# A change to a kernel

A Trainium2 kernel in raw Bass. Each change is traced through the code before it is run; then its result is given, and at the end why.

## The inputs

From the reference program:

~~~python
D_MODEL = 1024
BATCH = 1
SEQ = 1024
DEPTH = 1
GRID_W = 64
CTX_LEN = 256
RET_HEADS = 4
RET_DV = D_MODEL // (2 * RET_HEADS)
RET_DK = RET_DV // 2
HG_HEADS = 4
HG_DV = D_MODEL // (2 * HG_HEADS)
HG_DK = HG_DV
RET_QK_W = RET_HEADS * RET_DK
RET_V_W = RET_HEADS * RET_DV
HG_K_W = HG_HEADS * HG_DK
HG_V_W = HG_HEADS * HG_DV
PROJ_WIDTHS = (RET_QK_W, RET_QK_W, RET_V_W, RET_V_W, HG_K_W, HG_K_W, HG_K_W, HG_V_W, HG_V_W)
PROJ_W = sum(PROJ_WIDTHS)
CHUNK = 64
ROPE_BASE = 10000.0
EPS = 1e-6
N_EXPERTS = 32
TOP_K = 4
D_FF = D_MODEL
SWIGLU_LIMIT = 7.0
SWIGLU_ALPHA = 1.702
MOE_BLOCK = 128
kernel_name = "hybrid_retention_hgrn2_moe_dit"
_drawn_inputs = setup_inputs
def setup_inputs(seed: int = 0) -> dict:
    key = jax.random.key(seed)
    ks = jax.random.split(key, 20)
    f32 = jnp.float32
    sd = D_MODEL ** -0.5
    nrm = lambda k, s: jax.random.normal(k, s, f32)
    return {
        "x": nrm(ks[0], (BATCH, SEQ, D_MODEL)),
        "c": nrm(ks[1], (BATCH, D_MODEL)),
        "ctx": nrm(ks[2], (BATCH, CTX_LEN, D_MODEL)),
        "c_ctx": nrm(ks[3], (D_MODEL,)),
        "w_ada": nrm(ks[4], (DEPTH, D_MODEL, 6 * D_MODEL)) * sd,
        "b_ada": nrm(ks[5], (DEPTH, 6 * D_MODEL)) * 0.02,
        "norm_mix_w": 1.0 + 0.02 * nrm(ks[6], (DEPTH, D_MODEL)),
        "norm_ffn_w": 1.0 + 0.02 * nrm(ks[7], (DEPTH, D_MODEL)),
        "w_in": nrm(ks[8], (DEPTH, D_MODEL, PROJ_W)) * sd,
        "w_out": nrm(ks[9], (DEPTH, D_MODEL, D_MODEL)) * sd,
        "hg_lb": nrm(ks[10], (DEPTH + 1, 2, HG_K_W)) * 0.5,
        "hg_norm_w": 1.0 + 0.02 * nrm(ks[11], (DEPTH, HG_DV)),
        "router_w": nrm(ks[12], (DEPTH, D_MODEL, N_EXPERTS)) * sd,
        "router_b": nrm(ks[13], (DEPTH, N_EXPERTS)) * 0.01,
        "w1": nrm(ks[14], (DEPTH, N_EXPERTS, D_MODEL, 2 * D_FF)) * sd,
        "b1": nrm(ks[15], (DEPTH, N_EXPERTS, 2 * D_FF)) * 0.02,
        "w2": nrm(ks[16], (DEPTH, N_EXPERTS, D_FF, D_MODEL)) * (D_FF ** -0.5),
        "b2": nrm(ks[17], (DEPTH, N_EXPERTS, D_MODEL)) * 0.02,
        "norm_final_w": 1.0 + 0.02 * nrm(ks[18], (D_MODEL,)),
    }
def setup_inputs(seed=0):
    import zlib
    import numpy as np
    out = dict(_drawn_inputs(seed))
    spreads = {}
    factors = {'hg_lb': 2.714,
     'hg_norm_w': 2.982,
     'router_b': 2.855,
     'b1': 6.587,
     'b2': 8.0,
     'norm_final_w': 2.874}
    for name, (base, spread) in spreads.items():
        noise = np.random.default_rng([zlib.crc32(name.encode()), seed]).standard_normal(out[name].shape)
        drawn = base * np.exp(spread * noise) if base else spread * noise
        out[name] = jnp.asarray(drawn.astype(out[name].dtype))
    for name, factor in factors.items():
        out[name] = (out[name] * factor).astype(out[name].dtype)
    return out
~~~

## The kernel

This version passes the check below. Parts that the changes do not touch are left out, as marked.

~~~python
from contextlib import ExitStack
import numpy as np
import concourse.bass as bass
from concourse import mybir
F32 = mybir.dt.float32
F32R = mybir.dt.float32r
U32 = mybir.dt.uint32
I32 = mybir.dt.int32
ALU = mybir.AluOpType
ACT = mybir.ActivationFunctionType
AX = mybir.AxisListType
P = 128
D = 1024
KT = D // P
CTX, SEQ = 256, 1024
CT, LT = CTX // P, SEQ // P
NT = CT + LT
# ... lines 18 to 22 left out
NE = 32
# ... lines 24 to 29 left out
SLOTS = 4
WSLOT = 2048
# ... lines 32 to 34 left out
def constants():
    p = np.arange(P)
    f = np.float32
    out = {"ident": np.eye(P, dtype=f)}
# ... lines 39 to 57 left out
    out["earlier"] = (s < q).astype(f)
# ... lines 59 to 75 left out
    def wait(self, n=None):
# ... lines 77 to 100 left out
def modulate(nc, m, dram, keep):
    with ExitStack() as ctx:
        t = Machine(nc, ctx)
        xt = t.sb("xt", [P, NT, D])
        acc = t.sb("acc", [P, 4 * D])
        rows = t.sb("rows", [48, P])
        cols = t.sb("cols", [P, 48])
        sc = t.sb("sc", [P, 2, KT])
        scs = t.sb("scs", [P, 2, KT])
        square = t.sb("square", [P, D])
        ms = t.sb("ms", [P, NT])
        rstd = t.sb("rstd", [P, NT])
# ... lines 113 to 116 left out
        arow = t.sb("arow", [1, 4 * D])
        tp = [t.ps(f"tp{i}") for i in range(4)]
        pa = t.ps("pa")
        pr = [t.ps(f"pr{i}") for i in range(2)]
        x_in = [t.sem(f"x_in{i}") for i in range(NT)]
        c_in = t.sem("c_in")
        acc_in = t.sem("acc_in")
        zeroed = t.sem("zeroed")
        squared = t.sem("squared")
        ms_ready = t.sem("ms_ready")
        root_ready = t.sem("root_ready")
        normed = t.sem("normed")
        turned = t.sem("turned")
# ... lines 130 to 134 left out
        ada_cols = t.sem("ada_cols")
        dve = t.sem("mod_dve")
        acc_done = t.sem("acc_done")
        row_summed = t.sem("row_summed")
        row_ready = t.sem("row_ready")
        row_out = t.sem("row_out")
        lb_part = t.sem("lb_part")
# ... lines 142 to 147 stand in the diff
        def _(sp):
            sp.dma_start(dram["lists"], dram["empty_lists"]).then_inc(keep["emptied"], 16)
            sp.dma_start(dram["sum"][SEQ:, :], dram["spare_rows"]).then_inc(keep["emptied"], 16)
            sp.dma_start(ident[:], dram["ident"]).then_inc(keep["const_in"], 16)
            sp.dma_start(rows[0:16, :], dram["b_ada"][0, 0:2 * D].rearrange("(r p) -> r p", p=P)).then_inc(c_in, 16)
            sp.dma_start(rows[16:24, :], dram["norm_mix_w"][0].rearrange("(r p) -> r p", p=P)).then_inc(c_in, 16)
            sp.dma_start(rows[24:40, :], dram["hg_lb"].rearrange("a b (r p) -> (a b r) p", p=P)).then_inc(c_in, 16)
            sp.dma_start(sc[:, 0, :], dram["c"][0].rearrange("(p k) -> p k", k=KT)).then_inc(c_in, 16)
            sp.dma_start(sc[:, 1, :], dram["c_ctx"].rearrange("(p k) -> p k", k=KT)).then_inc(c_in, 16)
            sp.wait_ge(zeroed, 1)
            sp.dma_start(acc[0:1, :], dram["b_ada"][0:1, 2 * D:]).then_inc(acc_in, 16)
            for i in range(NT):
                src = dram["ctx"][0] if i < CT else dram["x"][0]
# ... lines 161 to 168 stand in the diff
            sp.wait_ge(row_ready, 8)
            sp.dma_start(dram["ada_rows"], arow[:]).then_inc(row_out, 16)
            sp.wait_ge(row_out, 16)
        @block.scalar
        def _(act):
            act.wait_ge(c_in, 80)
            act.activation(scs[:], sc[:], ACT.Sigmoid).then_inc(silu_part, 1)
# ... lines 176 to 178 left out
            for i in range(NT):
                act.wait_ge(x_in[i], 16)
                if i:
                    act.wait_ge(squared, i)
                act.activation(square[:], xt[:, i, :], ACT.Square, accum_out=ms[:, i:i + 1]).then_inc(squared, 1)
            act.wait_ge(ms_ready, 1)
            act.activation(rstd[:], ms[:], ACT.Sqrt).then_inc(root_ready, 1)
            for i in range(NT):
                for b in range(2):
# ... lines 188 to 193 stand in the diff
            v.memset(acc[:], 0.0).then_inc(zeroed, 1)
            v.memset(ones[:], 1.0).then_inc(zeroed, 1)
            v.wait_ge(silu_part, 1)
            v.tensor_tensor(sc[:], sc[:], scs[:], ALU.mult).then_inc(s_ready, 1)
            v.wait_ge(cols_turned, 1)
            v.tensor_copy(cols[:, 0:40], pa[:, 64:104]).then_inc(cols_ready, 1)
# ... lines 200 to 202 left out
            v.tensor_scalar(oml[:], lb[:], -1.0, 1.0, ALU.mult, ALU.add).then_inc(keep["lb_ready"], 1)
            v.wait_ge(squared, NT)
            v.tensor_scalar(ms[:], ms[:], 1.0 / D, EPS, ALU.mult, ALU.add).then_inc(ms_ready, 1)
            v.wait_ge(root_ready, 1)
# ... lines 207 to 212 stand in the diff
            c.link(v.tensor_tensor(bcol[:], pv[:, 0:8, :], bias[:, 0:8].unsqueeze(2).to_broadcast((P, 8, 2)), ALU.add))
            c.link(v.tensor_tensor(acol[:], pv[:, 8:16, :], bias[:, 8:16].unsqueeze(2).to_broadcast((P, 8, 2)), ALU.add))
            c.link(v.tensor_scalar(acol[:], acol[:], 1.0, None, ALU.add))
            c.link(v.tensor_tensor(acol[:], acol[:], cols[:, 16:24].unsqueeze(2).to_broadcast((P, 8, 2)), ALU.mult))
            v.wait_ge(evacuated, 2 * NT)
# ... lines 218 to 234 stand in the diff
            pe.wait_ge(c_in, 80)
# ... lines 236 to 249 stand in the diff
                    if n >= 4:
                        pe.wait_ge(evacuated, n - 3)
# ... lines 252 to 260 stand in the diff
                pe.matmul(pr[j % 2][0:1, :], ones[:], acc[:, j * 512:(j + 1) * 512], start=True, stop=True).then_inc(row_summed, 1)
def project(pe, out, uT, tile, w, cols):
    for k in range(KT):
        mm = pe.matmul(out, uT[:, k, tile * P:(tile + 1) * P], w[:, k, cols], start=(k == 0), stop=(k == KT - 1))
    return mm
def retention(nc, m, dram, keep):
    with ExitStack() as ctx:
        t = Machine(nc, ctx)
        vqk = t.sb("r_vqk", [P, NT, 256])
# ... lines 270 to 273 left out
        kd = t.sb("r_kd", [P, NT, P])
# ... lines 275 to 301 left out
        turned, qT_ready, kT_ready, qdT_ready = t.sem("r_turned"), t.sem("r_qT_ready"), t.sem("r_kT_ready"), t.sem("r_qdT_ready")
        s_done, st_ready = t.sem("r_s_done"), t.sem("r_st_ready")
        o_done, squared, ms_ready, root_ready, o_ready, o_out = (t.sem("r_" + x) for x in ("o_done", "squared", "ms_ready", "root_ready", "o_ready", "o_out"))
        slots, landed, released = keep["slots"], keep["landed"], keep["released"]
        uT, ident = keep["uT"], keep["ident"]
        w0 = slots[0][:].rearrange("p (k n) -> p k n", k=KT)
        w1 = slots[1][:].rearrange("p (k n) -> p k n", k=KT)
        base = 3 * KT // SLOTS
        win = dram["w_in"][0].rearrange("(k p) n -> p k n", p=P)
# ... lines 311 to 316 left out
        def _(sp):
            sp.wait_ge(released[0], base)
            sp.wait_ge(released[1], base)
            sp.dma_start(cos[:].rearrange("p a b -> p (a b)"), dram["cos"]).then_inc(trig_in, 16)
            sp.dma_start(sin[:].rearrange("p a b -> p (a b)"), dram["sin"]).then_inc(trig_in, 16)
            with sp.Fori(0, HEADS) as h:
# ... lines 323 to 326 left out
                sp.dma_start(w0[:, :, 0:128], win[:, :, bass.ds(at_v, P)]).then_inc(landed[0], 16)
                sp.dma_start(w0[:, :, 128:192], win[:, :, bass.ds(at_q, RDK)]).then_inc(landed[0], 16)
                sp.dma_start(w0[:, :, 192:256], win[:, :, bass.ds(at_k, RDK)]).then_inc(landed[0], 16)
                sp.wait_ge(g_done, h * 2)
                alone(sp, s_passed)
                sp.dma_start(w1[:, :, 0:128], win[:, :, bass.ds(at_g, P)]).then_inc(landed[1], 16)
# ... lines 333 to 341 left out
        def _(pe):
            pe.wait_ge(keep["u_ready"], 2 * KT)
            with pe.Fori(0, HEADS) as h:
                pe.wait_ge(landed[0], h * 48 + (L0 + 48))
                pe.wait_ge(gate_ready, h * 2)
                for g in range(NT // 2):
                    if g >= 2:
                        pe.wait_ge(vqk_ready, h * 5 + (g - 1))
                    for i in range(2):
                        mm = project(pe, pj[g % 2][:, i * 256:(i + 1) * 256], uT, 2 * g + i, w0, slice(0, 256))
                    mm.then_inc(vqk_done, 1)
                pe.wait_ge(landed[1], h * 16 + (L1 + 16))
                for g in range(2):
                    pe.wait_ge(vqk_ready, h * 5 + (4 + g))
                    for i in range(4):
                        mm = project(pe, pj[(g + 1) % 2][:, i * P:(i + 1) * P], uT, CT + 4 * g + i, w1, slice(0, 128))
                    mm.then_inc(g_done, 1)
                for n in range(4):
# ... lines 360 to 367 left out
                    for i in range(4):
                        tt = pe.transpose(tb[n % 2][:, i * P:(i + 1) * P], src[:, 4 * (n % 2) + i, :], ident[:])
                    tt.then_inc(turned, 1)
                pe.wait_ge(decayed, h + 1)
                pe.wait_ge(o_ready, h * LT)
                for g in range(3):
                    for i in range(4 if g < 2 else 2):
                        mm = pe.matmul(pu[g][:, i * P:(i + 1) * P], kd[:, 4 * g + i, :], vqk[:, 4 * g + i, 0:P], start=True, stop=True)
                    mm.then_inc(u_done, 1)
                pe.wait_ge(dve, h * DVE_STEPS + STATES_AT)
                for g in range(2):
                    pe.wait_ge(qT_ready, h * 2 + (g + 1))
                    pe.wait_ge(kT_ready, h * 2 + (g + 1))
                    for i in range(4):
                        mm = pe.matmul(pu[g][:, i * P:(i + 1) * P], kT[:, 4 * g + i, :], qT[:, 4 * g + i, :], start=True, stop=True)
                    mm.then_inc(s_done, 1)
                for g in range(2):
                    pe.wait_ge(qdT_ready, h * 2 + (g + 1))
                    pe.wait_ge(st_ready, h * 2 + (g + 1))
                    for i in range(4):
                        j = 4 * g + i
                        pe.matmul(po[g][:, i * P:(i + 1) * P], st[:, j, :], vqk[:, CT + j, 0:P], start=True, stop=False)
                        mm = pe.matmul(po[g][:, i * P:(i + 1) * P], qdT[:, j, :], state[:, j, :], start=False, stop=True)
                    mm.then_inc(o_done, 1)
        @block.scalar
        def _(act):
            with act.Fori(0, HEADS) as h:
                act.wait_ge(o_done, h * 2)
                for g in range(NT // 2):
                    act.wait_ge(vqk_done, h * 5 + (g + 1))
                    act.activation(vqk[:, 2 * g:2 * g + 2, :], pj[g % 2][:].rearrange("p (i n) -> p i n", i=2), ACT.Copy).then_inc(vqk_ready, 1)
# ... lines 399 to 401 left out
                for g in range(2):
                    act.wait_ge(turned, h * 4 + (g + 1))
                    act.activation(qT[:, 4 * g:4 * g + 4, :], tb[g][0:RDK, :].rearrange("p (i n) -> p i n", i=4), ACT.Copy).then_inc(qT_ready, 1)
                for g in range(2):
                    act.wait_ge(turned, h * 4 + (g + 3))
                    act.activation(qdT[:, 4 * g:4 * g + 4, :], tb[g][:].rearrange("p (i n) -> p i n", i=4), ACT.Copy).then_inc(qdT_ready, 1)
                for g in range(2):
                    act.wait_ge(o_done, h * 2 + (g + 1))
                    for i in range(4):
                        j = 4 * g + i
                        if j:
                            act.wait_ge(squared, h * LT + j)
                        act.activation(sq[:], po[g][:, i * P:(i + 1) * P], ACT.Square, accum_out=ms[:, j:j + 1]).then_inc(squared, 1)
                act.wait_ge(ms_ready, h + 1)
                act.activation(ms[:], ms[:], ACT.Sqrt).then_inc(root_ready, 1)
        @block.vector
        def _(v):
            v.wait_ge(trig_in, 32)
            with v.Fori(0, HEADS) as h:
                c = Steps(v, dve, h * DVE_STEPS)
                v.wait_ge(vqk_ready, h * 5 + 5)
                a = vqk[:, CT:NT, P:].rearrange("p i (q f d) -> p i q f d", q=2, f=2)
# ... lines 424 to 444 left out
                for g in range(2):
                    v.wait_ge(turned, h * 4 + (g + 1))
                    v.tensor_copy(kT[:, 4 * g:4 * g + 4, :], tb[g][RDK:, :].rearrange("p (i n) -> p i n", i=4)).then_inc(kT_ready, 1)
                v.wait_ge(u_done, h * 3 + 3)
                U = lambda b, i: pu[i // 4][b * RDK:(b + 1) * RDK, (i % 4) * P:(i % 4 + 1) * P]
# ... lines 450 to 463 left out
                v.wait_ge(squared, h * LT + LT)
                v.tensor_scalar(ms[:], ms[:], 1.0 / P, EPS, ALU.mult, ALU.add).then_inc(ms_ready, 1)
                v.wait_ge(root_ready, h + 1)
# ... lines 467 to 471 left out
def hgrn2(nc, m, dram, keep):
    with ExitStack() as ctx:
# ... lines 474 to 488 left out
        val = t.sb("h_val", [P, NT, P])
        gate = t.sb("h_gate", [P, LT, P])
        sigg = t.sb("h_sigg", [P, LT, P])
        ktok = [t.sb(f"h_ktok{d}", [P, NT, P]) for d in range(2)]
        state = [t.sb(f"h_state{d}", [P, LT + 1, P]) for d in range(2)]
        total = t.sb("h_total", [P, 2, NT])
# ... lines 495 to 507 left out
        names = """const_in dve bounds z_done z_sig logf q_done q_sig q_ready v_done v_ready g_done g_sig gate_ready
        cumulated keys_ready pool_sub exped dec_ready turned ktok_ready u_done lev_sub lev_exp lev_ready s_done
         st_ready o_done squared ms_ready root_ready o_ready o_out s_passed""".split()
        S = {x: t.sem("h_" + x) for x in names}
        slots, landed = keep["slots"], keep["landed"]
        uT, ident = keep["uT"], keep["ident"]
        W = [slots[i][:].rearrange("p (k n) -> p k n", k=KT) for i in range(3)]
# ... lines 515 to 517 left out
        RNG = [(0, CTX), (CTX, CTX + 512), (CTX + 512, N)]
# ... lines 519 to 550 left out
        def _(pe):
            with pe.Fori(0, HEADS) as h:
                pe.wait_ge(S["gate_ready"], h * 2)
                pe.wait_ge(landed[0], h * 32 + (L[0] + 32))
                for d in range(2):
                    for j, (a, z) in enumerate(RNG):
# ... lines 557 to 559 left out
                        for k in range(KT):
                            mm = pe.matmul(pj[n % 2][:, 0:z - a], W[0][:, k, d * P:(d + 1) * P], uT[:, k, a:z], start=(k == 0), stop=(k == KT - 1))
                        mm.then_inc(S["z_done"], 1)
                pe.wait_ge(landed[1], h * 32 + (L[1] + 32))
                for j in range(2):
                    pe.wait_ge(S["z_sig"], h * 6 + (5 + j))
                    for k in range(KT):
                        mm = pe.matmul(pj[j][:], W[1][:, k, 0:P], uT[:, k, RNG[j + 1][0]:RNG[j + 1][1]], start=(k == 0), stop=(k == KT - 1))
                    mm.then_inc(S["q_done"], 1)
                for g in range(3):
# ... lines 570 to 573 left out
                    for i in range(min(4, NT - 4 * g)):
                        mm = project(pe, pj[g % 2][:, i * P:(i + 1) * P], uT, 4 * g + i, W[1], slice(P, 2 * P))
                    mm.then_inc(S["v_done"], 1)
                pe.wait_ge(landed[2], h * 16 + (L[2] + 16))
                for g in range(2):
                    pe.wait_ge(S["v_ready"], h * 3 + (g + 2))
                    for i in range(4):
                        mm = project(pe, pj[(g + 1) % 2][:, i * P:(i + 1) * P], uT, CT + 4 * g + i, W[2], slice(0, P))
# ... lines 582 to 593 left out
                for d in range(2):
                    for g in range(3):
# ... lines 596 to 601 left out
                        for i in range(min(4, NT - 4 * g)):
                            c = 4 * g + i
                            mm = pe.matmul(ps[bank][:, i * P:(i + 1) * P], ktok[d][:, c, :], val[:, c, :], start=True, stop=True)
                        mm.then_inc(S["u_done"], 1)
                pe.wait_ge(S["dve"], h * STEPS + STATES_AT)
                def scores(half, i):
# ... lines 608 to 615 left out
                    for l, hl in enumerate(LEVELS[:2]):
# ... lines 617 to 620 left out
                    for r in range(1, NM):
                        mm = pe.matmul(bank[r // 4][:, (r % 4) * P:(r % 4 + 1) * P], wk[:, r + 1, c], wq[:, r + 1, c], start=True, stop=True)
                    mm.then_inc(S["s_done"], 1)
                def output(j):
# ... lines 625 to 629 left out
                    for d in range(2):
                        mm = pe.matmul(out, qdec[d][:, j * P:(j + 1) * P], state[d][:, j, :], start=False, stop=(d == 1))
                    mm.then_inc(S["o_done"], 1)
# ... lines 633 to 639 left out
        def _(act):
            with act.Fori(0, HEADS) as h:
                act.wait_ge(S["bounds"], h + 1)
                act.wait_ge(S["lev_ready"], h * 2)
                for d in range(2):
                    for j, (a, z) in enumerate(RNG):
# ... lines 646 to 655 left out
                for g in range(3):
                    act.wait_ge(S["v_done"], h * 3 + (g + 1))
                    n = min(4, NT - 4 * g)
                    act.activation(val[:, 4 * g:4 * g + n, :], pj[g % 2][:, 0:n * P].rearrange("p (i n) -> p i n", i=n), ACT.Copy).then_inc(S["v_ready"], 1)
# ... lines 660 to 677 left out
                def turned_keys():
                    for n in range(6):
                        d, g = n // 3, n % 3
                        m_ = min(4, NT - 4 * g)
                        act.wait_ge(S["turned"], h * 6 + (n + 1))
                        act.activation(ktok[d][:, 4 * g:4 * g + m_, :], tb[n % 2][:, 0:m_ * P].rearrange("p (i n) -> p i n", i=m_), ACT.Copy).then_inc(S["ktok_ready"], 1)
                def square(half):
                    act.wait_ge(S["o_done"], h * LT + (half + 1) * HT)
                    for j in range(half * HT, half * HT + HT):
                        if j:
                            act.wait_ge(S["squared"], h * LT + j)
                        act.activation(sq[:], po[:, (j % HT) * P:(j % HT + 1) * P], ACT.Square, accum_out=ms[:, j:j + 1]).then_inc(S["squared"], 1)
                    act.wait_ge(S["ms_ready"], h * 2 + (half + 1))
                    act.activation(ms[:, half * HT:(half + 1) * HT], ms[:, half * HT:(half + 1) * HT], ACT.Sqrt).then_inc(S["root_ready"], 1)
# ... lines 692 to 697 left out
        def _(g):
            with g.Fori(0, HEADS) as h:
# ... lines 700 to 702 left out
                g.tensor_tensor(c3(kdec[0]), c3(cum[0])[:, :, P - 1:P].to_broadcast((P, NT, P)), c3(cum[0]), ALU.subtract).then_inc(S["pool_sub"], 1)
# ... lines 704 to 707 left out
                for half in range(2):
                    g.wait_ge(S["s_done"], h * LT + half * HT)
                    for l, hl in enumerate(LEVELS):
# ... lines 711 to 720 left out
        def _(v):
            v.wait_ge(keep["lb_ready"], 2)
            c = Steps(v, S["bounds"])
            for n, (src, sign) in enumerate([(keep["lb"], 1.0), (keep["oml"], 1.0), (keep["oml"], -1.0)]):
                v.tensor_scalar(bound[:, :, :, n], src[:].rearrange("p (d h) -> p h d", d=2), sign, None, ALU.mult).then_inc(keep["bound_part"], 1)
            v.wait_ge(keep["bound_part"], 3)
            v.wait_ge(S["const_in"], 48)
            with v.Fori(0, HEADS) as h:
# ... lines 729 to 748 left out
                for n, (buf, by) in enumerate([(kdec[0], key[0]), (kdec[1], key[1]), (qdec[0], q), (qdec[1], q)]):
                    v.wait_ge(S["exped"], h * 6 + (n + 1))
                    v.tensor_tensor(buf[:], buf[:], by[:], ALU.mult).then_inc(S["dec_ready"], 1)
                def levels(half):
# ... lines 753 to 756 left out
                    for l, hl in enumerate(LEVELS):
# ... lines 758 to 768 left out
                def states():
                    v.wait_ge(S["exped"], h * 6 + 6)
                    v.wait_ge(S["o_done"], h * LT)
                    U = lambda i: ps[i // 4][:, (i % 4) * P:(i % 4 + 1) * P]
# ... lines 773 to 778 left out
                    U = lambda i: ps[(3 + i // 4) % 4][:, (i % 4) * P:(i % 4 + 1) * P]
# ... lines 780 to 792 left out
                def finish(half):
                    sl = slice(half * HT, half * HT + HT)
                    v.wait_ge(S["squared"], h * LT + (half + 1) * HT)
                    v.tensor_scalar(ms[:, sl], ms[:, sl], 1.0 / P, EPS, ALU.mult, ALU.add).then_inc(S["ms_ready"], 1)
                    v.wait_ge(S["root_ready"], h * 2 + (half + 1))
# ... lines 798 to 812 left out
def route(nc, m, dram, keep):
    with ExitStack() as ctx:
# ... lines 815 to 818 left out
        rw = t.sb("o_rw", [P, KT, NE])
        rb = t.sb("o_rb", [P, NE])
        b2 = t.sb("o_b2", [NE, D])
        earlier = t.sb("o_earlier", [P, P])
# ... lines 823 to 833 left out
        vT = t.sb("o_vT", [P, KT, P])
# ... lines 835 to 851 left out
        cnt = t.sb("o_cnt", [NE, 2])
        more = t.sb("o_more", [NE, 3, PARTS])
        units = t.sb("o_units", [NE, 4, UNITS])
        mine = t.sb("o_mine", [NE, PARTS, UNITS])
        iota = t.sb("o_iota", [NE, UNITS + 1 + 2 * PARTS])
# ... lines 857 to 863 stand in the diff
        merged_in, x_in, v_out = ([t.sem(f"o_{n}{j}") for j in range(2)] for n in ("merged_in", "x_in", "v_out"))
        ident = keep["ident"]
# ... lines 866 to 885 stand in the diff
            with sp.Fori(0, LT // 2) as t_:
                at = [sp.snap(t_ * (2 * P) + j * P) for j in range(2)]
                for j in range(2):
                    sp.wait_ge(S["turned"], t_ * 8)
                    alone(sp, S["s_passed"])
                    sp.wait_ge(S["h_ready"], t_ * 2)
# ... lines 892 to 894 left out
                for j in range(2):
                    sp.wait_ge(S["v_ready"], t_ * 2 + (j + 1))
                    alone(sp, S["s_passed"])
                    sp.dma_start(dram["v_rows"][bass.ds(at[j], P), :], vv[j][:]).then_inc(v_out[j], 16)
            for i in range(LT):
                sp.wait_ge(S["out_ready"], i + 1)
                sp.dma_start(dram["sum"][i * P:(i + 1) * P, :], h_[:, i, :]).then_inc(S["sum_out"], 16)
            for j in range(2):
                sp.wait_ge(v_out[j], 8 * LT)
# ... lines 904 to 910 stand in the diff
                    for n in range(2):
                        if j:
                            pe.wait_ge(S["mT_ready"], t_ * 4 + (n + 1))
                        else:
                            pe.wait_ge(S["vT_ready"], t_ * 4)
                        for k in range(4):
                            tt = pe.transpose(tb[n][:, k * P:(k + 1) * P], mt[j][:, (4 * n + k) * P:(4 * n + k + 1) * P], ident[:])
                        tt.then_inc(S["turned"], 1)
                    pe.wait_ge(S["mT_ready"], t_ * 4 + (2 * j + 2))
                    pe.wait_ge(S["h_ready"], t_ * 2)
                    for c in range(4):
                        for k in range(KT):
                            mm = pe.matmul(py[j][:, c // 2, (c % 2) * 256:(c % 2 + 1) * 256], mT[j][:, k, :], W[c][:, k, :], start=(k == 0), stop=(k == KT - 1))
                    mm.then_inc(S["y_done"], 1)
                for j in range(2):
                    pe.wait_ge(S["v_ready"], t_ * 2 + (j + 1))
                    for n in range(2):
                        if j:
                            pe.wait_ge(S["vT_ready"], t_ * 4 + (n + 1))
                        for k in range(4):
                            tt = pe.transpose(tb[n][:, k * P:(k + 1) * P], vv[j][:, (4 * n + k) * P:(4 * n + k + 1) * P], ident[:])
                        tt.then_inc(S["turned"], 1)
                    pe.wait_ge(S["vT_ready"], t_ * 4 + (2 * j + 2))
                    pe.wait_ge(S["lg_ready"], t_ * 2 + j)
# ... lines 935 to 940 stand in the diff
            pe.matmul(pp[:, 0:LT * NE], ones[:], seen[:, 0:LT, :].rearrange("p i e -> p (i e)"), start=False, stop=True).then_inc(S["placed_done"], 1)
            pe.wait_ge(S["dense_ready"], 1)
            for i in range(LT):
                tt = pe.transpose(tb[i // 4][0:NE, (i % 4) * P:(i % 4 + 1) * P], dense[:, i, :], ident[:])
            tt.then_inc(S["denseT_done"], 1)
            pe.wait_ge(S["denseT_ready"], 2)
            for i in range(LT):
                if i >= 2:
                    pe.wait_ge(S["out_ready"], i - 1)
                for n in range(2):
                    mm = pe.matmul(py[i % 2][:, n, :], denseT[:, i, :], b2[:, n * 512:(n + 1) * 512], start=True, stop=True)
                mm.then_inc(S["bias_done"], 1)
            pe.matmul(pl[0:NE, 0:1], seen[:, LT, :], ones[:, 0:1], start=True, stop=True).then_inc(S["counted"], 1)
            pe.wait_ge(S["unit_step"], 1)
            pe.matmul(pl[0:NE, 0:1], earlier[0:NE, 0:NE], n_parts[:], start=True, stop=True).then_inc(S["counted"], 1)
# ... lines 956 to 958 left out
        def _(act):
            with act.Fori(0, LT // 2) as t_:
                def root(j):
                    act.wait_ge(S["h_ready"], t_ * 2 + (j + 1))
                    act.wait_ge(S["squared"], t_ * 2 + j)
                    act.activation(sq[:], h_[:, bass.ds(t_ * 2 + j, 1), :].rearrange("p a n -> p (a n)"), ACT.Square, accum_out=ms[j][:]).then_inc(S["squared"], 1)
                    act.wait_ge(S["ms_ready"], t_ * 2 + (j + 1))
                    act.activation(ms[j][:], ms[j][:], ACT.Sqrt).then_inc(S["root_ready"], 1)
                def turned(j, what, to, ready):
                    for n in range(2):
                        act.wait_ge(S["turned"], t_ * 8 + (4 * what + 2 * j + n + 1))
                        if what:
                            act.wait_ge(S["logits_done"], t_ * 2 + j)
                        act.activation(to[:, 4 * n:4 * n + 4, :], tb[n][:].rearrange("p (k n) -> p k n", k=4), ACT.Copy).then_inc(S[ready], 1)
# ... lines 973 to 980 stand in the diff
            act.wait_ge(S["denseT_done"], 1)
            for n in range(2):
                act.activation(denseT[:, 4 * n:4 * n + 4, :], tb[n][0:NE, :].rearrange("p (i n) -> p i n", i=4), ACT.Copy).then_inc(S["denseT_ready"], 1)
        @block.vector
        def _(v):
            v.memset(ones[:], 1.0).then_inc(S["units_done"], 1)
            v.memset(seen[:, 0, :], 0.0).then_inc(S["seen_ready"], 1)
            v.wait_ge(S["const_in"], 16 * NCONST)
# ... lines 989 to 991 left out
            with v.Fori(0, LT // 2) as t_:
                c = Steps(v, S["dve"], t_ * STEPS + 2)
                for j in range(2):
                    h = h_[:, bass.ds(t_ * 2 + j, 1), :].rearrange("p a n -> p (a n)")
                    v.wait_ge(S["y_done"], t_ * 2 + (j + 1))
                    v.wait_ge(x_in[j], t_ * 16 + 16)
                    c.link(v.tensor_tensor(h, py[j][:].rearrange("p a n -> p (a n)"), g1[:], ALU.mult))
                    v.tensor_tensor(h, h, x[j][:], ALU.add).then_inc(S["h_ready"], 1)
                    v.wait_ge(S["squared"], t_ * 2 + (j + 1))
                    v.tensor_scalar(ms[j][:], ms[j][:], 1.0 / D, EPS, ALU.mult, ALU.add).then_inc(S["ms_ready"], 1)
                    v.wait_ge(S["root_ready"], t_ * 2 + (j + 1))
                    c.link(v.reciprocal(ms[j][:], ms[j][:]))
                    v.wait_ge(v_out[j], t_ * 16)
                    v.wait_ge(S["turned"], t_ * 8)
                    c.link(v.scalar_tensor_tensor(vv[j][:], h, ms[j][:], scale[:], ALU.mult, ALU.mult))
                    v.tensor_tensor(vv[j][:], vv[j][:], shift[:], ALU.add).then_inc(S["v_ready"], 1)
# ... lines 1008 to 1084 left out
def experts(nc, m, dram, keep):
    with ExitStack() as ctx:
        t = Machine(nc, ctx)
        NB = CAP // P
        PIECES, RING = 12, 4
        KH = KT // 2
        more = [t.sb_twice(f"e_slot{i}", [P, WSLOT]) for i in range(SLOTS, PIECES)]
        raw = keep["slots"] + [x[0] for x in more]
        wlo = keep["slots_r"] + [x[1] for x in more]
        whi = [t.sb(f"e_whi{i}", [P, WSLOT], F32R) for i in range(RING)]
# ... lines 1095 to 1111 left out
        names = """const_in set b1_high b1_ready lists_in mid_ready next_ready now_ready pick_ready gates_ready whi_made wlo_dve wlo_pool
        piece_done glu_ready hid_taken sig_made lin_ready act_ready turned hi_made lo_made y_taken scattered
        g_passed a_passed s_passed""".split()
        S = {n: t.sem("e_" + n) for n in names}
        w_in = [t.sem(f"e_w_in{i}") for i in range(PIECES)]
        gath = [t.sem(f"e_gath{i}") for i in range(NB)]
        ident, U, own = keep["ident"], keep["units"], keep["own"]
# ... lines 1119 to 1139 left out
        def _(sp):
            sp.dma_start(g2[:], dram["ada_rows"][:, 3 * D:].to_broadcast((P, D))).then_inc(S["const_in"], 16)
            for i in range(2):
                sp.dma_start(yo[i * NE:(i + 1) * NE].rearrange("p b n -> p (b n)"), dram["b1"][0]).then_inc(S["const_in"], 16)
            def load(i, e):
                w = (dram["w1"] if i < 8 else dram["w2"])[0][bass.ds(e, 1), :, :].rearrange("a (k p) n -> p (a k) n", p=P)[:, i % 2 * KH:(i % 2 + 1) * KH, :]
                to = raw[i][:].rearrange("p (k n) -> p k n", k=KH)
                if i < 8:
                    for f in range(2):
                        col = f * D + i // 2 * 256
                        sp.dma_start(to[:, :, f * 256:(f + 1) * 256], w[:, :, col:col + 256]).then_inc(w_in[i], 16)
                else:
                    col = (i // 2 - 4) * 512
                    sp.dma_start(to, w[:, :, col:col + 512]).then_inc(w_in[i], 32)
# ... lines 1154 to 1163 left out
            for i in range(PIECES):
                sp.wait_ge(w_in[i], n_units * 32 + 32)
                alone(sp, S["s_passed"])
        @block.gpsimd
        def _(g):
# ... lines 1169 to 1183 left out
            with g.Fori(0, n_units) as u:
# ... lines 1185 to 1190 left out
                g.wait_ge(S["turned"], u * GROUPS + FIRST)
# ... lines 1192 to 1218 left out
        def _(pe):
# ... lines 1220 to 1235 left out
            with pe.Fori(0, n_units) as u:
# ... lines 1237 to 1246 left out
                def products(out, hi, lo, nb, i):
                    wait_rest(pe, i, u)
                    wh, wl = whi[i % RING][:], wlo[i][:]
                    for b in range(nb):
                        c = slice(b * P, (b + 1) * P)
                        for k in range(KH):
# ... lines 1253 to 1255 left out
                            mm = pe.matmul(out[:, b, :], lo[:, kk, c], wh[:, w], start=False, stop=(kk == KT - 1))
# ... lines 1257 to 1420 left out
def finish(nc, m, dram, keep):
    with ExitStack() as ctx:
# ... lines 1423 to 1427 left out
        w_in, squared, ms_ready, root_ready, inv_ready, ready, out = (t.sem("f_" + n) for n in ("w_in", "squared", "ms_ready", "root_ready", "inv_ready", "ready", "out"))
# ... lines 1429 to 1465 left out
def build(nc, dram, stages=99):
    with ExitStack() as ctx:
# ... lines 1468 to 1473 left out
        slots = [m.sb_twice(f"slot{i}", [P, WSLOT]) for i in range(SLOTS)]
        keep = dict(
            slots=[x[0] for x in slots], slots_r=[x[1] for x in slots],
            landed=[m.sem(f"landed{i}") for i in range(SLOTS)], released=[m.sem(f"released{i}") for i in range(SLOTS)],
            ident=m.sb("ident", [P, P]), const_in=m.sem("const_in"),
# ... lines 1479 to 1498 left out
    arrays, dram = {}, {}
# ... lines 1500 to 1508 left out
~~~

## The check

Each version is built for the chip and then run in the instruction-level simulator with its race detector on. The run must end, and the outputs must be finite and agree with the reference within bounds. A version can fail by a data race, a semaphore race, a deadlock, NaN or inf, wrong values, a read of memory that it has not written, or a refusal by the build. The simulator fills memory that was never written with NaN and refuses most reads of bytes that still belong to an earlier tile. The race detector takes semaphore waits and drains, with what follows from them, as order. Queue order serves between TensorE's matmuls and transposes, except in the row-tile case below; on another engine it does not order a compute instruction's write after an earlier compute instruction's read, whatever the distance. It also counts as data races, when nothing orders them, two engines on one PSUM bank and 32-partition quadrant, reads included; two matmuls from different row tiles of one tiling mode into one bank and quadrant; and two Pool instructions in which different Q7 cores both read or both write the same 16 partitions, the cores being counted from each operand's start partition. A wait on an engine's compute instruction covers its earlier compute instructions. Most reads of SBUF or PSUM bytes last written under another tensor's name are refused, padding included.

## Change 1, to the kernel above

~~~diff
--- before.py
+++ after.py
@@ -142,6 +142,8 @@
         slots, landed, released = keep["slots"], keep["landed"], keep["released"]
         uT, lb, oml = keep["uT"], keep["lb"], keep["oml"]
         ident = keep["ident"]
+        others = [(g, k) for g in (1, 2) for k in range(KT)]
+        PLAN = [(0, n // 3) if n % 3 == 0 else others[n - n // 3 - 1] for n in range(3 * KT)]
         ctx.callback(t.clear)
         block = ctx.enter_context(nc.Block())
         @block.sync
@@ -161,8 +163,7 @@
                 r = i if i < CT else i - CT
                 sp.dma_start(xt[:, i, :], src[r * P:(r + 1) * P, :]).then_inc(x_in[i], 16)
             wa = dram["w_ada"][0].rearrange("(p k) n -> p k n", k=KT)
-            for n in range(3 * KT):
-                g, k = n // KT, n % KT
+            for n, (g, k) in enumerate(PLAN):
                 if n >= SLOTS:
                     sp.wait_ge(released[n % SLOTS], n // SLOTS)
                 sp.dma_start(slots[n % SLOTS][:], wa[:, k, g * WSLOT:(g + 1) * WSLOT]).then_inc(landed[n % SLOTS], 16)
@@ -188,6 +189,9 @@
                     n = 2 * i + b
                     act.wait_ge(turned, n + 1)
                     act.activation(uT[:, 4 * b:4 * b + 4, i * P:(i + 1) * P], tp[n % 4][:].rearrange("p (k t) -> p k t", k=4), ACT.Copy).then_inc(evacuated, 1)
+            for j in range(8):
+                act.wait_ge(row_summed, j + 1)
+                act.activation(arow[:, j * 512:(j + 1) * 512], pr[j % 2][0:1, :], ACT.Copy).then_inc(row_ready, 1)
         @block.vector
         def _(v):
             c = Steps(v, dve)
@@ -207,6 +211,15 @@
             c.link(v.reciprocal(rstd[:], rstd[:]))
             for i in range(NT):
                 v.tensor_scalar(xt[:, i, :], xt[:, i, :], rstd[:, i:i + 1], None, ALU.mult).then_inc(normed, 1)
+            v.wait_ge(acc_in, 16)
+            for n, (g, k) in enumerate(PLAN):
+                if g:
+                    v.wait_ge(landed[n % SLOTS], 16 * (n // SLOTS + 1))
+                    before = [m_ for m_ in range(n) if PLAN[m_][0]]
+                    if before:
+                        v.wait_ge(released[before[-1] % SLOTS], before[-1] // SLOTS + 1)
+                    a = acc[:, (g - 1) * WSLOT:g * WSLOT]
+                    v.scalar_tensor_tensor(a, slots[n % SLOTS][:], sc[:, 0, k:k + 1], a, ALU.mult, ALU.add).then_inc(released[n % SLOTS], 1)
             v.wait_ge(ada_cols, 1)
             pv = pa[:, 0:32].rearrange("p (j b) -> p j b", b=2)
             bias = cols[:, 0:16]
@@ -218,17 +231,6 @@
             for k in range(KT):
                 for b, (a, z) in enumerate([(CTX, N), (0, CTX)]):
                     v.tensor_scalar(uT[:, k, a:z], uT[:, k, a:z], acol[:, k, b:b + 1], bcol[:, k, b:b + 1], ALU.mult, ALU.add).then_inc(keep["u_ready"], 1)
-            v.wait_ge(acc_in, 16)
-            for n in range(KT, 3 * KT):
-                g, k = n // KT - 1, n % KT
-                v.wait_ge(landed[n % SLOTS], 16 * (n // SLOTS + 1))
-                if k:
-                    v.wait_ge(released[(n - 1) % SLOTS], (n - 1) // SLOTS + 1)
-                a = acc[:, g * WSLOT:(g + 1) * WSLOT]
-                v.scalar_tensor_tensor(a, slots[n % SLOTS][:], sc[:, 0, k:k + 1], a, ALU.mult, ALU.add).then_inc(released[n % SLOTS], 1)
-            for j in range(8):
-                v.wait_ge(row_summed, j + 1)
-                v.tensor_copy(arow[:, j * 512:(j + 1) * 512], pr[j % 2][0:1, :]).then_inc(row_ready, 1)
         @block.tensor
         def _(pe):
             pe.wait_ge(keep["const_in"], 16)
@@ -236,14 +238,14 @@
             pe.transpose(pa[:, 64:104], rows[0:40, :], ident[0:40, 0:40]).then_inc(cols_turned, 1)
             pe.wait_ge(s_ready, 1)
             pe.wait_ge(cols_ready, 1)
-            for k in range(KT):
-                pe.wait_ge(landed[k % SLOTS], 16 * (k // SLOTS + 1))
+            def columns(k):
+                n = 3 * k
+                pe.wait_ge(landed[n % SLOTS], 16 * (n // SLOTS + 1))
                 for j in range(16):
-                    mm = pe.matmul(pa[:, 2 * j:2 * j + 2], slots[k % SLOTS][:, j * P:(j + 1) * P], sc[:, :, k],
+                    mm = pe.matmul(pa[:, 2 * j:2 * j + 2], slots[n % SLOTS][:, j * P:(j + 1) * P], sc[:, :, k],
                                    start=(k == 0 and j == 0), stop=(k == KT - 1), skip_group_check=True)
-                mm.then_inc(released[k % SLOTS], 1)
-            pe.matmul(pa[:, 504:505], ident[:], ident[:, 0:1], start=True, stop=True, skip_group_check=True).then_inc(ada_cols, 1)
-            for i in range(NT):
+                mm.then_inc(released[n % SLOTS], 1)
+            def turn(i):
                 pe.wait_ge(normed, i + 1)
                 for b in range(2):
                     n = 2 * i + b
@@ -252,9 +254,15 @@
                     for k in range(4):
                         tt = pe.transpose(tp[n % 4][:, k * P:(k + 1) * P], xt[:, i, (4 * b + k) * P:(4 * b + k + 1) * P], ident[:])
                     tt.then_inc(turned, 1)
+            for k in range(KT):
+                columns(k)
+                if 1 <= k <= NT // 2:
+                    turn(2 * k - 2)
+                    turn(2 * k - 1)
+            pe.matmul(pa[:, 504:505], ident[:], ident[:, 0:1], start=True, stop=True, skip_group_check=True).then_inc(ada_cols, 1)
             pe.wait_ge(zeroed, 2)
             for j in range(8):
-                n = 3 * KT - 1 if j >= 4 else 2 * KT - 1
+                n = PLAN.index((2 if j >= 4 else 1, KT - 1))
                 pe.wait_ge(released[n % SLOTS], n // SLOTS + 1)
                 if j >= 2:
                     pe.wait_ge(row_ready, j - 1)
@@ -857,7 +865,7 @@
         tb = [t.ps(f"o_tb{i}") for i in range(2)]
         py = [t.ps(f"o_py{j}", [P, 2, 512]) for j in range(2)]
         pl, pp = t.ps("o_pl"), t.ps("o_pp")
-        names = """const_in dve turned mT_ready y_done h_ready squared ms_ready root_ready v_ready
+        names = """w_in late_in const_in dve turned mT_ready y_done h_ready squared ms_ready root_ready v_ready
         vT_ready logits_done lg_ready top_ready exped sel_ready placed_done dense_ready denseT_done denseT_ready bias_done out_ready
         sum_out dest_ready scattered seen_ready counted unit_step units_done v_passed s_passed""".split()
         S = {n: t.sem("o_" + n) for n in names}
@@ -866,20 +874,20 @@
         W = [keep["slots"][i][:].rearrange("p (k n) -> p k n", k=KT) for i in range(4)]
         ctx.callback(t.clear)
         block = ctx.enter_context(nc.Block())
-        NCONST = 16
+        NCONST = 9
         STEPS = 2 * 3
         @block.sync
         def _(sp):
             wo = dram["w_out"][0].rearrange("(k p) n -> p k n", p=P)
             for j in range(4):
-                sp.dma_start(W[j], wo[:, :, j * 256:(j + 1) * 256]).then_inc(S["const_in"], 16)
+                sp.dma_start(W[j], wo[:, :, j * 256:(j + 1) * 256]).then_inc(S["w_in"], 16)
+            sp.dma_start(rw[:], dram["router_w"][0].rearrange("(k p) e -> p k e", p=P)).then_inc(S["w_in"], 16)
             for n, dst in enumerate((g1, shift, scale, g2)):
                 sp.dma_start(dst[:], dram["ada_rows"][:, n * D:(n + 1) * D].to_broadcast((P, D))).then_inc(S["const_in"], 16)
             sp.dma_start(fw[:], dram["norm_ffn_w"].to_broadcast((P, D))).then_inc(S["const_in"], 16)
-            sp.dma_start(rw[:], dram["router_w"][0].rearrange("(k p) e -> p k e", p=P)).then_inc(S["const_in"], 16)
             sp.dma_start(rb[:], dram["router_b"].to_broadcast((P, NE))).then_inc(S["const_in"], 16)
-            sp.dma_start(b2[:], dram["b2"][0]).then_inc(S["const_in"], 16)
-            sp.dma_start(earlier[:], dram["earlier"]).then_inc(S["const_in"], 16)
+            sp.dma_start(b2[:], dram["b2"][0]).then_inc(S["late_in"], 16)
+            sp.dma_start(earlier[:], dram["earlier"]).then_inc(S["late_in"], 16)
             sp.dma_start(tokens[:], dram["tokens"]).then_inc(S["const_in"], 16)
             sp.dma_start(experts[:], dram["experts"]).then_inc(S["const_in"], 16)
             sp.dma_start(iota[:], dram["unit_ids"]).then_inc(S["const_in"], 16)
@@ -904,7 +912,7 @@
             sp.wait_ge(S["sum_out"], 16 * LT)
         @block.tensor
         def _(pe):
-            pe.wait_ge(S["const_in"], 16 * NCONST)
+            pe.wait_ge(S["w_in"], 16 * 5)
             with pe.Fori(0, LT // 2) as t_:
                 for j in range(2):
                     pe.wait_ge(merged_in[j], t_ * 16 + 16)
@@ -935,6 +943,7 @@
                     for k in range(KT):
                         mm = pe.matmul(pl[:, 0:NE], vT[:, k, :], rw[:, k, :], start=(k == 0), stop=(k == KT - 1))
                     mm.then_inc(S["logits_done"], 1)
+            pe.wait_ge(S["late_in"], 16 * 2)
             pe.wait_ge(S["sel_ready"], 1)
             pe.wait_ge(S["seen_ready"], 1 + LT)
             pe.matmul(pp[:, 0:LT * NE], earlier[:], sel[:].rearrange("p i e -> p (i e)"), start=True, stop=False)
@@ -973,8 +982,8 @@
                 turned(0, 0, mT[0], "mT_ready")
                 turned(1, 0, mT[1], "mT_ready")
                 root(0)
+                turned(0, 1, vT, "vT_ready")
                 root(1)
-                turned(0, 1, vT, "vT_ready")
                 turned(1, 1, vT, "vT_ready")
             act.wait_ge(S["top_ready"], 1)
             act.activation(ex[:], ex[:], ACT.Exp).then_inc(S["exped"], 1)
~~~

### Trace

1. Hunks in order, judgement later.
 - Modulate setup: `others` and `PLAN` give a new order for the 24 pieces of `w_ada`.
 - SP: pieces load in `PLAN` order into `slots[n % 4]`, with `landed` and `released`.
 - ACT: gains the eight copies from `pr[j % 2]` to `arow`, with `row_summed` and `row_ready`.
 - DVE: accumulation into `acc` moves ahead of `ada_cols`; the `arow` copies leave.
 - PE: `columns(k)` on piece 3k, interleaved with `turn(i)`; row-sum waits use `PLAN.index`.
 - Route: semaphores `w_in` and `late_in` are split from `const_in`; `NCONST` goes 16 to 9; PE waits change.
 - Route ACT: `turned(0, 1, vT, ...)` moves before `root(1)`.

2. `PLAN` by hand: n=0 (0,0); n=1 `others[0]`=(1,0); n=2 `others[1]`=(1,1); n=3 (0,1); n=4 `others[2]`=(1,2); n=11 `others[11-3-1]`=`others[7]`=(1,7); n=13 `others[8]`=(2,0); n=23 `others[15]`=(2,7). All 24 pieces appear once. Each slot still receives six, so `base = 3 * KT // SLOTS` = 6 still matches `released`.

3. Can a wait on `released` be met by the wrong engine's increment? Slot 0 holds n=0 (PE), 4 (DVE), 8 (DVE), 12 (PE), 16, 20. Piece n, from n=4 on, is loaded only after `sp.wait_ge(released[n % SLOTS], n // SLOTS)`, and its consumer waits for `landed` at `16 * (n // SLOTS + 1)`. The increments of one slot are therefore chained, and value c always means the c-th. There is one DMA in flight per `landed` semaphore, so each multiple of 16 names one completed DMA.

4. Does the interleaving deadlock? SP issues n=0..3 freely; n=4 needs PE's piece 0, n=5 DVE's 1, n=6 DVE's 2, n=7 PE's 3. PE does `columns(0)`, `columns(1)` (piece 3, no release needed), then `turn(0)`, `turn(1)`, which need `normed` 1 and 2. DVE makes all ten `normed` before touching any piece, behind `squared`, `root_ready` and earlier steps; lines 200 to 202 are left out and unchanged.
 PE's `cols_ready` and `s_ready` come from DVE before that. ACT evacuates as `turned` rises. At k=5 `turn(8)`, `turn(9)` finish the ten tiles; transpose group 19 waits `evacuated` 16, which ACT supplies after `turned` 16. Then `columns(6)` and `columns(7)` need n=18 and 21; n=18 needs piece 14 and n=21 needs piece 17, both DVE's. Behind `acc_in`, DVE's loop depends only on `landed` and on its own earlier updates, then it waits `ada_cols`. PE does not wait for anything DVE issues after `ada_cols`. No cycle.

5. DVE now reads `sc` earlier. It was written on DVE by `v.tensor_tensor(sc[:], sc[:], scs[:], ALU.mult)`, and the Trainium skill warns that back-to-back DVE instructions do not make a read after write safe. Previously `ada_cols` implied PE's `s_ready`; that path is gone. Is there another? DVE increments `ms_ready` on a later instruction, ACT waits it before `root_ready`, and DVE executes `v.wait_ge(root_ready, 1)` before the new loop. A wait on an engine's compute instruction covers its earlier compute instructions, so the `sc` write is ordered.

6. `acc`: the memset raises `zeroed`, SP waits 1 before writing row 0, and `v.wait_ge(acc_in, 16)` precedes the first update. For n=1 `before` is empty; n=2 waits `released[1]` ≥1; n=4 waits `released[2]` ≥1; n=23 waits n=22, `released[2]` ≥6. Every read-modify-write is ordered behind its predecessor. Columns are `(g - 1) * WSLOT`, so g=1 gives 0:2048 and g=2 gives 2048:4096.

7. Row sums: j<4 waits n=11, `released[3]` ≥3; slot 3 holds 3, 7, 11, so its third increment is the last g=1 update. j≥4 waits n=23, `released[3]` ≥6. ACT copies after `row_summed` j+1; PE reuses `pr[j % 2]` only at `row_ready` j-1, the copy from j-2. ACT may read fp32 PSUM and write SBUF. `arow` is filled by 8×512 = 4096 columns before SP's `row_ready` 8. ACT reaches this loop after all evacuations, which do not depend on it.

8. PSUM: `pa` accumulates over k with `start` only at k=0, j=0. Do the interleaved transposes clear its written bits? They target `tp` banks, and the skill limits a first-matmul clear to its own bank. DVE reads `pa` before `cols_ready` and after `ada_cols`, with PE held before one and finished before the other. ACT reading `pr` or `tp` uses other banks. DVE later updates `uT` only after `evacuated` 20. Closed.

9. Route counts: `w_in` has four `W` plus `rw`, 5. `late_in` has `b2` and `earlier`, 2. `const_in` has four `ada_rows` tiles, `fw`, `rb`, `tokens`, `experts`, `iota`: 9. Together 16, the old total, so none is left out. PE reads `W` and `rw` after `w_in` 80, and `earlier` and `b2` after `late_in` 32. PE also reads `ones`, written by DVE before later DVE increments such as `seen_ready` that PE waits on. DVE's wait uses `16 * NCONST` = 144. The printed readers of the moved tiles are all PE; DVE lines 989 to 991 and 1008 to 1084 are left out. Two more semaphores are small growth whose total cannot be formed.

10. Route ACT, trip t=0. `root(0)` gives `squared` 1 and `root_ready` 1; DVE makes `v_ready` 1 with no need of `root(1)`. PE, having completed both `y_done` steps after `mT_ready` 4, transposes `vv[0]`: `turned` 5, 6. ACT's `turned(0, 1, ...)` waits exactly 5, 6 and `logits_done` 0. DVE for j=1 reaches `h_ready` 2 and waits `squared` 2; ACT then runs `root(1)`. PE does logits 0 (`vT_ready` 2, `lg_ready` 0) and waits `v_ready` 2, which comes. `turned(1, 1, ...)` then waits 7, 8 and `logits_done` 1. Trip 3 shifts to `turned` 29..32 and `logits_done` 6, 7. No cycle.

11. Hazards of that move: `tb[n]` is rewritten for `vv[0]` after `mT_ready` 4 and for `vv[1]` after `vT_ready` n+1. `vT` is overwritten after `logits_done`. `sq` in `root(1)` still waits `squared` 2t+1. `ms[1]` is rewritten only after `h_ready` 2t+2, which covers DVE's previous-trip reads. Did anyone lean on `vT_ready` implying `root(1)`? DVE waits `squared` and `root_ready` itself.

12. No fault was met. The riskiest new access is DVE's early read of `sc`, closed by `v.wait_ge(root_ready, 1)`. What remains is the left-out DVE code in route. The forecast is a pass.

Verdict before the run: it passes the check (chance of passing: 90 in 100).

### Result

The version passed the check.

## Why change 1 passed

A near version failed with a semaphore race:

~~~text
SemaphoreRace: PE (I-2690) waits for semaphore $201 o_w_in >= 80, which can be met by SP (I-2606) (incremented it to 16), SP (I-2607) (incremented it to 32), SP (I-2608) (incremented it to 48), SP (I-2609) (incremented it to 64), SP (I-2610) (incremented it to 80) and also by SP (I-2608) (incremented it to 48), SP (I-2609) (incremented it to 64), SP (I-2610) (incremented it to 80), SP (I-2617) (incremented it to 96), SP (I-2618) (incremented it to 112): on hardware the wait may pass after either.
~~~

From that version to this one (the hunks that bear on the fault; 7 others are left out):

~~~diff
--- before.py
+++ after.py
@@ -858,5 +866,5 @@
         py = [t.ps(f"o_py{j}", [P, 2, 512]) for j in range(2)]
         pl, pp = t.ps("o_pl"), t.ps("o_pp")
-        names = """w_in const_in dve turned mT_ready y_done h_ready squared ms_ready root_ready v_ready
+        names = """w_in late_in const_in dve turned mT_ready y_done h_ready squared ms_ready root_ready v_ready
         vT_ready logits_done lg_ready top_ready exped sel_ready placed_done dense_ready denseT_done denseT_ready bias_done out_ready
         sum_out dest_ready scattered seen_ready counted unit_step units_done v_passed s_passed""".split()
@@ -879,6 +887,6 @@
             sp.dma_start(fw[:], dram["norm_ffn_w"].to_broadcast((P, D))).then_inc(S["const_in"], 16)
             sp.dma_start(rb[:], dram["router_b"].to_broadcast((P, NE))).then_inc(S["const_in"], 16)
-            sp.dma_start(b2[:], dram["b2"][0]).then_inc(S["w_in"], 16)
-            sp.dma_start(earlier[:], dram["earlier"]).then_inc(S["w_in"], 16)
+            sp.dma_start(b2[:], dram["b2"][0]).then_inc(S["late_in"], 16)
+            sp.dma_start(earlier[:], dram["earlier"]).then_inc(S["late_in"], 16)
             sp.dma_start(tokens[:], dram["tokens"]).then_inc(S["const_in"], 16)
             sp.dma_start(experts[:], dram["experts"]).then_inc(S["const_in"], 16)
@@ -936,5 +944,5 @@
                         mm = pe.matmul(pl[:, 0:NE], vT[:, k, :], rw[:, k, :], start=(k == 0), stop=(k == KT - 1))
                     mm.then_inc(S["logits_done"], 1)
-            pe.wait_ge(S["w_in"], 16 * 7)
+            pe.wait_ge(S["late_in"], 16 * 2)
             pe.wait_ge(S["sel_ready"], 1)
             pe.wait_ge(S["seen_ready"], 1 + LT)
~~~

The easiest place to break was the split of route's load semaphore. In this version `w_in` is incremented by five DMAs (four `W[j]` and `rw`), 16 each, and PE's first wait is `pe.wait_ge(S["w_in"], 16 * 5)`, that is 80, the semaphore's whole total. Only all five together can meet it. `b2` and `earlier` count on `late_in`, whose wait of 32 is again its whole total.

In the near version those two loads also incremented `w_in`, so seven DMAs could raise it to 112, while PE still waited for 80 first. The message names both sets: I-2606 to I-2610, or I-2608, I-2609, I-2610, I-2617 and I-2618. The second set leaves out I-2606 and I-2607, likely the loads of `W[0]` and `W[1]`, which PE could then read before they land. The later wait for `16 * 7` could not repair the earlier one.

The rule comes from the message, and the DMA skill page supports it: completion is not FIFO per issuing engine, and two DMAs in flight on one semaphore can fill each other's count.

The reordered `PLAN` is safe for a related reason: `released` gates the next load of a slot, so each `landed` semaphore has one DMA in flight.

The trace in hindsight. The forecast was right. Step 9 decided it by counting 5, 2 and 9 increments against waits of 80, 32 and 144. It did not state the rule that a wait below the total that can be in flight may be met by other DMAs; step 3 applied that idea only to `landed`. The numbers recount: piece 11 gives `released[3]` 3, piece 23 gives 6, and trip 3 gives `turned` 29 to 32.

Step 9's check of the moved tiles' readers covers only the printed ones, and step 10's account of DVE reaching j=1 rests partly on left-out DVE lines; step 10 also does not trace the wait for `lg_ready` 1 before the second logits. The pass settles those doubts for the simulator; a chip was not run.

To carry over. When DMA loads are regrouped onto semaphores, count every increment that can be in flight at each wait: a wait below that total does not say which loads landed, so loads awaited at different points need separate semaphores, or the later loads must be issued only after a wait for the earlier ones to complete.
